# A change to a kernel

A Trainium2 kernel in Tile. Each change is traced through the code before it is run; then its result is given, and at the end why.

## The inputs

From the reference program:

~~~python
D_MODEL = 2048
BATCH = 1
SEQ = 512
DEPTH = 1
N_META = 16
EPS = 1e-6
D_MIX = D_MODEL
GLA_WIDTH = D_MIX // 4
GLA_HEADS = 4
GLA_DV = GLA_WIDTH // GLA_HEADS
GLA_DK = GLA_DV // 2
GLA_RANK = 16
GLA_TAU = 16.0
GLA_CHUNK = 64
DIFF_WIDTH = D_MIX // 4
DIFF_HEADS = 4
DIFF_DV = DIFF_WIDTH // DIFF_HEADS
DIFF_DQK = DIFF_DV // 2
Q_BLOCK = 128
N_BUCKETS = 32
MAX_DISTANCE = 128
SSD_WIDTH = D_MIX // 2
SSD_HEADDIM = 64
SSD_HEADS = SSD_WIDTH // SSD_HEADDIM
SSD_GROUPS = 2
SSD_STATE = 128
SSD_CONV = 5
SSD_CHUNK = 128
SSD_CONV_DIM = SSD_WIDTH + 2 * SSD_GROUPS * SSD_STATE
IN_SIZES = (
    GLA_HEADS * GLA_DK, GLA_HEADS * GLA_DK, GLA_WIDTH, GLA_WIDTH, 2 * GLA_RANK,
    2 * DIFF_HEADS * DIFF_DQK, 2 * DIFF_HEADS * DIFF_DQK, DIFF_WIDTH, DIFF_WIDTH,
    SSD_WIDTH, SSD_CONV_DIM, 2 * SSD_HEADS,
)
IN_TOTAL = sum(IN_SIZES)
kernel_name = 'hybrid_gla_diffattn_ssd_encoder'
_first_inputs = setup_inputs
_narrow_inputs = setup_inputs
~~~

The reference program's inputs, by name, type and shape:

~~~text
x: float32 [1, 512, 2048]
meta_tokens: float32 [16, 2048]
rel_bias: float32 [32, 4]
final_norm_w: float32 [2048]
norm_w: float32 [1, 2048]
w_in: float32 [1, 2048, 6208]
w_out: float32 [1, 2048, 2048]
gla_wa2: float32 [1, 2, 16, 256]
gla_ba: float32 [1, 2, 256]
gla_norm_w: float32 [1, 128]
diff_lambda: float32 [1, 4, 64]
diff_norm_w: float32 [1, 128]
conv_w: float32 [1, 5, 1536]
conv_b: float32 [1, 1536]
ssd_A_log: float32 [1, 2, 16]
ssd_dt_bias: float32 [1, 2, 16]
ssd_D: float32 [1, 16]
ssd_norm_w: float32 [1, 1024]
~~~

## The kernel

This version passes the check below.

~~~python
from contextlib import ExitStack
import math
import concourse.bass as bass
import concourse.tile as tile
from concourse import mybir
from concourse._compat import with_exitstack
F32 = mybir.dt.float32
F32R = mybir.dt.float32r
U32 = mybir.dt.uint32
AF = mybir.ActivationFunctionType
ALU = mybir.AluOpType
AX = mybir.AxisListType
PSUM = bass.MemoryType.PSUM
DRAM = bass.MemoryType.DRAM
P = 128
NM = 16
S = 512
L = NM + S
HA = NM + 2 * P
HB = L - HA
HL = L // 2
D = 2048
KT = D // P
EPS = 1e-6
NC = 4
C_GQ, C_GK, C_GV, C_GG, C_CODE = 0, 256, 512, 1024, 1536
C_DQ, C_DK, C_DV, C_DG = 1568, 2080, 2592, 3104
C_Z, C_X, C_B, C_C, C_DT = 3616, 4640, 5664, 5920, 6176
NTAB = 1040
LAMBDA_INIT = 0.8 - 0.6 * math.exp(-0.3 * 0)
M_ID, M_LE, M_GE, M_ONE, M_DU, M_GT, M_LT, M_LEC, M_GEC = range(9)
def mm(nc, out, lhsT, rhs, start=True, stop=True):
    nc.tensor.matmul(out, lhsT=lhsT, rhs=rhs, start=start, stop=stop)
@with_exitstack
def encoder_kernel(ctx, tc, x, meta, rel_bias, final_norm_w, norm_w, w_in, w_out, gla_wa2, gla_ba,
                   gla_norm_w, diff_lambda, diff_norm_w, conv_w, conv_b, A_log, dt_bias, ssd_D,
                   ssd_norm_w, masks, umask, onehot, pick, out):
    nc = tc.nc
    ctx.enter_context(nc.allow_low_precision(reason="operands split exactly into two float32r parts"))
    ctx.enter_context(nc.allow_non_contiguous_dma(reason="small parameter rows"))
    const = ctx.enter_context(tc.tile_pool(name="const", bufs=1))
    upool = ctx.enter_context(tc.tile_pool(name="upool", bufs=1))
    wpool = ctx.enter_context(tc.tile_pool(name="wpool", bufs=2))
    wk = ctx.enter_context(tc.tile_pool(name="wk", bufs=1))
    small = ctx.enter_context(tc.tile_pool(name="small", bufs=4))
    dram = ctx.enter_context(tc.tile_pool(name="dram", bufs=1, space=DRAM))
    ps_m = ctx.enter_context(tc.tile_pool(name="ps_m", bufs=4, space=PSUM))
    ps_b = ctx.enter_context(tc.tile_pool(name="ps_b", bufs=4, space=PSUM))
    def pm():
        return ps_m.tile([P, 512], F32, name="pm", tag="pm")
    def pb():
        return ps_b.tile([P, 512], F32, name="pb", tag="pb")
    BUFS = {"ya": 12, "o": 8, "st": 12, "ev": 4, "w": 8}
    def slot(tag, shape=None, dt=F32, name=None):
        return wk.tile(shape or [P, 532], dt, name=name or tag, tag=tag, bufs=BUFS[tag])
    def cpy(out, in_, **kw):
        nc.scalar.activation(out, in_, AF.Copy, **kw)
    tt = nc.vector.tensor_tensor
    ts_ = nc.vector.tensor_scalar
    stt = nc.vector.scalar_tensor_tensor
    gtt = nc.gpsimd.tensor_tensor
    xv = x.rearrange("b (t p) d -> (b t) p d", p=P)
    xt = {}
    def load_x(t):
        for j in range(4):
            xt[t, j] = slot("ya" if t < 2 else "o", [P, 512], name="xt")
            nc.sync.dma_start(xt[t, j], xv[t][:, j * 512:(j + 1) * 512])
    warm = const.tile([P, 1], F32, name="warm")
    nc.vector.memset(warm, 0.0)
    nc.scalar.activation(warm, warm, AF.Exp)
    for i in range(2):
        mt = wpool.tile([P, 1024], F32, name="mt", tag="whi" if i else "wlo")
        nc.sync.dma_start(mt[0:NM], meta[:, i * 1024:(i + 1) * 1024])
        for j in range(2):
            xt[4, 2 * i + j] = mt[:, j * 512:(j + 1) * 512]
    load_x(0)
    mtile = const.tile([P, 5, P], F32, name="masks")
    nc.sync.dma_start(mtile[:, M_ID], masks[M_ID])
    ident = mtile[:, M_ID, :]
    load_x(1)
    vecs = slot("st", [92, P], name="vecs")
    nc.sync.dma_start(vecs[0:16], norm_w.rearrange("o (k p) -> (o k) p", p=P))
    nc.sync.dma_start(vecs[16:76], conv_w.rearrange("o k (j p) -> (o k j) p", p=P))
    nc.sync.dma_start(vecs[76:88], conv_b.rearrange("o (j p) -> (o j) p", p=P))
    nc.sync.dma_start(vecs[88:92].rearrange("h (z k) -> h z k", z=2),
                        gla_ba.rearrange("o z (h k) -> (o h) z k", h=4))
    mhalf = const.tile([P, 8], F32, name="mhalf")
    nc.gpsimd.memset(mhalf, -0.5)
    def rstd(ss, n, cols, rows=P):
        v = small.tile([P, 8], F32, name="rs_v", tag="rs_v")
        r = small.tile([P, 8], F32, name="rs_r", tag="rs_r")
        ts_(v[0:rows, 0:cols], ss, 1.0 / n, EPS, ALU.mult, ALU.add)
        gtt(r[0:rows, 0:cols], v[0:rows, 0:cols], mhalf[0:rows, 0:cols], ALU.pow)
        return r
    def wtile(shape, dt, name, tag):
        if tag is None:
            return wpool.tile(shape, dt, name=name, tag=name)
        return slot(tag, shape, dt, name=name)
    def wsplit(parts, shape, raw_tag=None, tag=None):
        raw = wtile(shape, F32, "wraw", raw_tag)
        for dst, src in parts(raw):
            nc.sync.dma_start(dst, src)
        hi = wtile(shape, F32R, "whi", tag)
        lo = wtile(shape, F32R, "wlo", tag)
        with tc.high_priority():
            cpy(hi, raw)
            tt(lo, raw, hi.bitcast(F32), ALU.subtract)
        return hi, lo
    win = w_in.rearrange("o (k p) c -> p (o k) c", p=P)
    wout = w_out.rearrange("o (k p) c -> p (o k) c", p=P)
    def t1_weights(c0, nk, tag):
        out_ = []
        for k0 in range(0, KT, 8):
            raw = wpool.tile([P, 8, P], F32, name="wraw")
            nc.sync.dma_start(raw, win[:, k0:k0 + 8, c0:c0 + P])
            for i in range(0, 8, nk):
                hi = slot(tag, [P, nk, P], F32R, name="whi")
                lo = slot(tag, [P, nk, P], F32R, name="wlo")
                cpy(hi, raw[:, i:i + nk])
                tt(lo, raw[:, i:i + nk], hi.bitcast(F32), ALU.subtract)
                out_.append((hi, lo))
        return out_
    def t1_half(acc, ws, hf):
        nk = KT // len(ws)
        o, us = (acc[0][:, 0:HA], slice(0, HA)) if hf == 0 else (acc[1][:, 0:HB], slice(HA, L))
        for k in range(KT):
            hi, lo = ws[k // nk]
            for n, (wt, ur) in enumerate(((hi, uh[k]), (hi, ul[k]), (lo, uh[k]))):
                mm(nc, o, wt[:, k % nk, :], ur[:, us], k == 0 and n == 0, k == KT - 1 and n == 2)
    def t1(cols, tokens=True):
        acc = (pm(), pm()) if tokens else (pm(),)
        for kc in range(2):
            ks = slice(kc * 8, kc * 8 + 8)
            c0 = cols[0][0]
            hi, lo = wsplit(lambda raw: [(raw, win[:, ks, c0:c0 + P])], [P, 8, P])
            for kk in range(8):
                k = kc * 8 + kk
                for n, (wt, ur) in enumerate(((hi, uh[k]), (hi, ul[k]), (lo, uh[k]))):
                    first = k == 0 and n == 0
                    last = k == KT - 1 and n == 2
                    if tokens:
                        mm(nc, acc[0][:, 0:HA], wt[:, kk, :], ur[:, 0:HA], first, last)
                        mm(nc, acc[1][:, 0:HB], wt[:, kk, :], ur[:, HA:L], first, last)
                    else:
                        mm(nc, acc[0], wt[:, kk, :], ur[:, NM:L], first, last)
        return acc if tokens else acc[0]
    def take(dst, acc, rows=slice(0, P), **kw):
        cpy(dst[rows, 0:HA], acc[0][rows, 0:HA], **kw)
        cpy(dst[rows, HA:L], acc[1][rows, 0:HB], **kw)
    def t2(src, c0, ah, al, off, order=tuple(range(KT)), nk=2):
        acc = [pm() for _ in range(NC)]
        for n in range(0, KT, nk):
            k0 = order[n]
            hi, lo = wsplit(lambda raw: [(raw, src[:, k0:k0 + nk, c0:c0 + 512])], [P, nk, 512])
            for t in range(NC):
                ts = slice(off + t * P, off + (t + 1) * P)
                for kk in range(nk):
                    k = k0 + kk
                    first = n == 0 and kk == 0
                    last = n == KT - nk and kk == nk - 1
                    mm(nc, acc[t], ah[k][:, ts], hi[:, kk, :], first, False)
                    mm(nc, acc[t], ah[k][:, ts], lo[:, kk, :], False, False)
                    mm(nc, acc[t], al[k][:, ts], hi[:, kk, :], False, last)
        return acc
    def v4(ap):
        return ap.rearrange("p (a b) -> p a b", a=4)
    uh = [upool.tile([P, L], F32R, name=f"uh{k}", tag=f"uh{k}") for k in range(KT)]
    ul = [upool.tile([P, L], F32R, name=f"ul{k}", tag=f"ul{k}") for k in range(KT)]
    b_w = t1_weights(C_B, 4, "st")
    comb_w = []
    for k0 in (0, 8):
        raw = slot("ev", [P, 8, 64], name="wraw")
        for i, c0 in enumerate((C_CODE, C_DT)):
            nc.sync.dma_start(raw[:, :, 32 * i:32 * i + 32], win[:, k0:k0 + 8, c0:c0 + 32])
        w_ = wpool.tile([P, 8, P], F32R, name="whi")
        cpy(w_[:, :, 0:64], raw)
        tt(w_[:, :, 64:P], raw, w_[:, :, 0:64].bitcast(F32), ALU.subtract)
        comb_w.append(w_)
    load_x(2)
    load_x(3)
    def comb_half(acc, hf):
        o, us = (acc[0][:, 0:HA], slice(0, HA)) if hf == 0 else (acc[1][:, 0:HB], slice(HA, L))
        for k in range(KT):
            for n, ur in enumerate((uh[k], ul[k])):
                mm(nc, o, comb_w[k // 8][:, k % 8, :], ur[:, us], k == 0 and n == 0, k == KT - 1 and n == 1)
    vt = const.tile([P, 92], F32, name="vt")
    pv = pb()
    nc.tensor.transpose(pv[:, 0:92], vecs, ident[0:92, 0:92])
    nc.vector.tensor_copy(vt, pv[:, 0:92])
    nw = vt[:, 0:16]
    gba = vt[:, 88:92]
    def normalize(t):
        rows = NM if t == 4 else P
        ss = small.tile([P, 1], F32, name="ss")
        ssq = small.tile([P, 5], F32, name="ssq", bufs=5)
        nc.gpsimd.memset(ssq[:, 4:5], EPS)
        for j in range(4):
            scr = slot("w")
            if j < (2 if t < 2 else 3):
                nc.scalar.activation(scr[0:rows, 0:512], xt[t, j][0:rows], AF.Square, scale=D ** -0.5,
                                     accum_out=ssq[0:rows, j:j + 1])
            else:
                nc.vector.tensor_tensor_reduce(scr[0:rows, 0:512], xt[t, j][0:rows], xt[t, j][0:rows], 1.0 / D, 0.0,
                                               ALU.mult, ALU.add, ssq[0:rows, j:j + 1])
        nc.vector.tensor_reduce(ss[0:rows], ssq[0:rows], AX.X, ALU.add)
        r = small.tile([P, 1], F32, name="r")
        gtt(r[0:rows], ss[0:rows], mhalf[0:rows, 0:1], ALU.pow)
        for j in range(4):
            if j == 3:
                cpy(xt[t, j][0:rows], xt[t, j][0:rows], scale=r[0:rows, 0:1])
            else:
                ts_(xt[t, j][0:rows], xt[t, j][0:rows], r[0:rows, 0:1], None, ALU.mult)
    def features(parts, us):
        for k in range(KT):
            pt = pb()
            n = 0
            for t in parts:
                rows = NM if t == 4 else P
                nc.tensor.transpose(pt[:, n:n + rows], xt[t, k // 4][0:rows, (k % 4) * P:(k % 4 + 1) * P],
                                    ident[0:rows, 0:rows])
                n += rows
            cpy(uh[k][:, us], pt[:, 0:n], scale=nw[:, k:k + 1])
            stt(ul[k][:, us], pt[:, 0:n], nw[:, k:k + 1], uh[k][:, us].bitcast(F32), ALU.mult, ALU.subtract)
    for t in (4, 0, 1):
        normalize(t)
    features((4, 0, 1), slice(0, HA))
    comb_ps, b_ps = (pm(), pm()), (pm(), pm())
    t1_half(b_ps, b_w, 0)
    comb_half(comb_ps, 0)
    for t in (2, 3):
        normalize(t)
    features((2, 3), slice(HA, L))
    t1_half(b_ps, b_w, 1)
    comb_half(comb_ps, 1)
    ut = const.tile([P, P], U32, name="umask")
    nc.sync.dma_start(ut, umask)
    row32 = const.tile([P, 80], F32, name="row32")
    nc.sync.dma_start(row32[:, 0:32], dt_bias.rearrange("o z h -> o (z h)").broadcast_to([P, 32]))
    nc.sync.dma_start(row32[:, 32:64], A_log.rearrange("o z h -> o (z h)").broadcast_to([P, 32]))
    nc.sync.dma_start(row32[:, 64:80], ssd_D.broadcast_to([P, 16]))
    gn = const.tile([P, 2, P], F32, name="gn")
    nc.sync.dma_start(gn[:, 0], gla_norm_w.broadcast_to([P, P]))
    nc.sync.dma_start(gn[:, 1], diff_norm_w.broadcast_to([P, P]))
    ts_(gn[:, 0], gn[:, 0], 0.5, None, ALU.mult)
    ts_(gn[:, 1], gn[:, 1], 1.0 - LAMBDA_INIT, 0.5, ALU.mult, ALU.mult)
    nc.sync.dma_start(mtile[:, 1:5], masks[1:5].rearrange("m p q -> p m q"))
    mstr = slot("w", [P, 4, P], name="mstr")
    nc.sync.dma_start(mstr, masks[5:9].rearrange("m p q -> p m q"))
    pks = slot("w", [P, 32], name="pks")
    nc.sync.dma_start(pks, pick.rearrange("p z h -> p (z h)"))
    pkr = const.tile([P, 32], F32R, name="pkr")
    cpy(pkr, pks)
    cwx = const.tile([P, 5, 8], F32, name="cwx")
    cwb = const.tile([P, 5, 4], F32, name="cwb")
    cvv = vt[:, 16:76].rearrange("p (k j) -> p k j", j=12)
    cbb = const.tile([P, 12], F32, name="cbb")
    ts_(cwx, cvv[:, :, 0:8], 0.25, None, ALU.mult)
    ts_(cwb, cvv[:, :, 8:12], 0.5, None, ALU.mult)
    ts_(cbb[:, 0:8], vt[:, 76:84], 0.25, None, ALU.mult)
    ts_(cbb[:, 8:12], vt[:, 84:88], 0.5, None, ALU.mult)
    comb = const.tile([P, L], F32, name="comb")
    for acc, us, n in ((comb_ps[0], slice(0, HA), HA), (comb_ps[1], slice(HA, L), HB)):
        cpy(comb[0:64, us], acc[64:P, 0:n])
        tt(comb[0:64, us], acc[0:64, 0:n], comb[0:64, us], ALU.add)
    ptd = pb()
    for c in range(NC):
        nc.tensor.transpose(ptd[:, c * P:c * P + 64], comb[0:64, NM + c * P:NM + (c + 1) * P], ident[0:64, 0:64])
    ptm = pb()
    nc.tensor.transpose(ptm[0:NM, 0:64], comb[0:64, 0:NM], ident[0:64, 0:64])
    dts = slot("w", [P, 3, 5, 32], name="dts")
    dtx, sp_e, sp_u = dts[:, 0], dts[:, 1], dts[:, 2]
    nc.gpsimd.memset(dtx, 0.0)
    tt(dtx[:, 0:4], v4(ptd)[:, :, 32:64], row32[:, None, 0:32].broadcast_to([P, 4, 32]), ALU.add)
    tt(dtx[0:NM, 4], ptm[0:NM, 32:64], row32[0:NM, 0:32], ALU.add)
    sp_l = slot("w", [P, 5, 32], name="sp_l")
    dtt = const.tile([P, 5, 32], F32, name="dtt")
    nc.scalar.activation(sp_e, dtx, AF.Abs)
    nc.scalar.activation(sp_e, sp_e, AF.Exp, scale=-1.0)
    ts_(sp_u, sp_e, 1.0, None, ALU.add)
    nc.scalar.activation(sp_l, sp_u, AF.Ln)
    stt(sp_e, sp_u, -1.0, sp_e, ALU.add, ALU.subtract)
    nc.scalar.activation(sp_u, sp_l, AF.Exp, scale=-1.0)
    tt(sp_e, sp_e, sp_u, ALU.mult)
    tt(sp_l, sp_l, sp_e, ALU.subtract)
    stt(dtt, dtx, 0.0, sp_l, ALU.max, ALU.add)
    ea = const.tile([P, 32], F32, name="ea")
    nc.scalar.activation(ea, row32[:, 32:64], AF.Exp)
    at = const.tile([P, 5, 32], F32, name="at")
    stt(at, dtt, -1.0, ea[:, None, :].broadcast_to([P, 5, 32]), ALU.mult, ALU.mult)
    pd = pb()
    for j, (m, z) in enumerate(((M_GT, 0), (M_LE, 0), (M_LT, 1), (M_GE, 1), (M_ONE, 0), (M_ONE, 1))):
        mm(nc, pd[:, j * 64:(j + 1) * 64], mstr[:, m - M_GT] if m >= M_GT else mtile[:, m, :],
           at[:, 0:4, z * 16:z * 16 + 16])
    mm(nc, pd[0:NM, 384:400], mstr[0:NM, 0, 0:NM], at[0:NM, 4, 0:16])
    dec = const.tile([P, 6, 4, 16], F32, name="dec")
    nc.scalar.activation(dec.rearrange("p a b c -> p (a b c)"), pd[:, 0:384], AF.Exp)
    Xs = const.tile([P, 2, 4, 16], F32, name="Xs")
    px = pb()
    for z in range(2):
        mm(nc, px[:, z * 64:(z + 1) * 64], mstr[:, 2 + z], at[:, 0:4, z * 16:z * 16 + 16])
    ts_(Xs[:, 0].rearrange("p c h -> p (c h)"), px[:, 0:64], -1.0, None, ALU.mult)
    nc.vector.tensor_copy(Xs[:, 1].rearrange("p c h -> p (c h)"), px[:, 64:128])
    Xr = slot("w", [P, S], F32R, name="Xr")
    for z in range(2):
        px = pb()
        for c in range(NC):
            mm(nc, px[0:32, c * P:(c + 1) * P], at[:, c, :], mstr[:, 2 + z])
        zs = slice(32 * z, 32 * z + 32)
        cpy(Xr[zs], px[0:32])
        tt(Xr[64 + 32 * z:96 + 32 * z], px[0:32], Xr[zs].bitcast(F32), ALU.subtract)
    xem = const.tile([NM, 16], F32, name="xem")
    nc.scalar.activation(xem, pd[0:NM, 384:400], AF.Exp)
    tt(xem, xem, dtt[0:NM, 4, 0:16], ALU.mult)
    xef = const.tile([P, 2, 4, 16], F32, name="xef")
    tt(xef[:, 0], dtt[:, 0:4, 0:16], dec[:, 0], ALU.mult)
    tt(xef[:, 1], dtt[:, 0:4, 16:32], dec[:, 2], ALU.mult)
    dtd = const.tile([P, 4, 16], F32, name="dtd")
    tt(dtd, dtt[:, 0:4, 0:16], dtt[:, 0:4, 16:32], ALU.subtract)
    def conv_tile(j, tag, cps=None):
        if cps is None:
            cps = t1([(C_X + j * P, P, 0)])
        xp = slot("ev", name="xp")
        nc.gpsimd.memset(xp[:, 0:2], 0.0)
        nc.gpsimd.memset(xp[:, 530:532], 0.0)
        take(xp[:, 2:530], cps)
        cw = cwx[:, :, j] if j < 8 else cwb[:, :, j - 8]
        acc = slot(tag, [P, L], name="acc")
        ts_(acc, xp[:, 0:L], cw[:, 0:1], cbb[:, j:j + 1], ALU.mult, ALU.add)
        for k in range(1, 5):
            stt(acc, xp[:, k:k + L], cw[:, k:k + 1], acc, ALU.mult, ALU.add)
        th = slot("ev", [P, L], name="th")
        nc.scalar.activation(th, acc, AF.Tanh, scale=2.0 if j < 8 else 1.0)
        stt(acc, th, 1.0, acc, ALU.add, ALU.mult)
        return acc
    def hb(ap):
        return ap[:, :, None].broadcast_to([ap.shape[0], ap.shape[1], 64])
    def h3(ap):
        return ap.rearrange("p (h d) -> p h d", d=64)
    def bc(ap):
        return ap[:, :, None].broadcast_to([P, 4, P])
    scd = const.tile([P, 2, NC], F32, name="scd")
    dfac = const.tile([P, NC, 16], F32, name="dfac")
    yacc = {}
    def ssd_decay(g):
        em = []
        for h in range(g * 8, g * 8 + 8):
            dtm = slot("w", [P, 4, P], name="dtm")
            gtt(dtm, mtile[:, None, M_LE, :].broadcast_to([P, 4, P]), bc(dtd[:, :, h]), ALU.mult)
            gtt(dtm, dtm, bc(dtt[:, 0:4, 16 + h]), ALU.add)
            sg = slot("w", [P, 4, P], name="sg")
            for z in range(2):
                px = pb()
                mm(nc, px, pkr[:, z * 16 + h:z * 16 + h + 1].broadcast_to([P, P]), Xr)
                for c in range(NC):
                    if z == 0:
                        nc.scalar.activation(sg[:, c], px[:, c * P:(c + 1) * P], AF.Identity, bias=Xs[:, 0, c, h:h + 1])
                    else:
                        stt(sg[:, c], px[:, c * P:(c + 1) * P], Xs[:, 1, c, h:h + 1], sg[:, c], ALU.subtract, ALU.min)
            m = slot("ya", [P, 4, P], name="m")
            nc.scalar.activation(m, sg, AF.Exp)
            tt(m, m, dtm, ALU.mult)
            em.append(m)
        return em
    def halves(src, hi, lo):
        cpy(hi, src)
        tt(lo, src, hi.bitcast(F32), ALU.subtract)
    def mm3(out, a, b):
        mm(nc, out, a[0], b[0], True, False)
        mm(nc, out, a[0], b[1], False, False)
        mm(nc, out, a[1], b[0], False, True)
    def ssd_group(g, em):
        BT = conv_tile(8 + g, "st", b_ps if g == 0 else None)
        CT = conv_tile(10 + g, "st")
        xfs = [conv_tile(4 * g + j, "o") for j in range(4)]
        G8 = slice(g * 8, g * 8 + 8)
        G8b = slice(16 + g * 8, 24 + g * 8)
        def cs(c):
            return slice(0, NM) if c == 4 else slice(NM + c * P, NM + (c + 1) * P)
        Bt = [slot("st", [P, 4, P], F32R, name="Bt") for _ in range(2)]
        pt = pb()
        for c in range(NC):
            nc.tensor.transpose(pt[:, c * P:(c + 1) * P], BT[:, cs(c)], ident)
        halves(v4(pt), *Bt)
        CTs = [slot("st", [P, L], F32R, name="CTs") for _ in range(2)]
        halves(CT, *CTs)
        Btm = small.tile([NM, P], F32, name="Btm", bufs=2)
        pt = pb()
        nc.tensor.transpose(pt[0:NM, 0:P], BT[:, 0:NM], ident)
        nc.vector.tensor_copy(Btm, pt[0:NM, 0:P])
        sc = slot("st", [P, 4, P], name="sc")
        pt = pb()
        for c in range(NC):
            mm(nc, pt[:, c * P:(c + 1) * P], BT[:, cs(c)], CT[:, cs(c)])
        cpy(sc, v4(pt))
        for c in range(NC):
            junk = small.tile([P, P], F32, name="junk", bufs=2)
            nc.vector.tensor_tensor_reduce(junk, sc[:, c], ident, 1.0, 0.0, ALU.mult, ALU.add, scd[:, g, c:c + 1])
            stt(dfac[:, c, G8], dtt[:, c, G8b], scd[:, g, c:c + 1], row32[:, 64 + g * 8:72 + g * 8],
                ALU.mult, ALU.add)
        xk = {}
        for c in (4, 0, 1, 2, 3):
            rows = NM if c == 4 else P
            pt = pb()
            for j in range(4):
                nc.tensor.transpose(pt[0:rows, j * P:(j + 1) * P], xfs[j][:, cs(c)], ident)
            xk[c] = slot("st", [P, 512], name="xk")
            cpy(xk[c][0:rows], pt[0:rows])
        for c in range(NC):
            py = pb()
            for i, m in enumerate(em):
                if c == 0:
                    tt(m, m, sc, ALU.mult)
                for hh in (slice(0, 64), slice(64, P)):
                    mm(nc, py[hh, i * 64:(i + 1) * 64], m[:, c, hh], xk[c][:, i * 64:(i + 1) * 64])
            ys = slot("o" if g else "ya", [P, 512], name="ya")
            yacc[g, c] = ys
            gtt(h3(ys), h3(xk[c]), hb(dfac[:, c, G8]), ALU.mult)
            tt(ys, py, ys, ALU.add)
        def state(z, c, S0):
            rows = NM if c == 4 else P
            xe = slot("w", [P, 512], name="xe")
            fac = xem[:, G8] if c == 4 else xef[:, z, c, G8]
            gtt(h3(xe[0:rows]), h3(xk[c][0:rows]), hb(fac), ALU.mult)
            p_ = pb()
            if c == 4:
                mm(nc, p_, Btm, xe[0:rows])
            else:
                xs = [slot("w", [P, 512], F32R, name="xs") for _ in range(2)]
                halves(xe, *xs)
                mm3(p_, [b_[:, c] for b_ in Bt], xs)
            Sn = slot("w", [P, 512], name="Sn")
            if S0 is None:
                cpy(Sn, p_)
            else:
                gtt(h3(Sn), h3(S0), hb(dec[:, 4 + z, c, G8]), ALU.mult)
                tt(Sn, p_, Sn, ALU.add)
            return Sn
        def yoff(z, c, S0):
            p_ = pb()
            Ss = [slot("w", [P, 512], F32R, name="Ss") for _ in range(2)]
            halves(S0, *Ss)
            mm3(p_, [c_[:, cs(c)] for c_ in CTs], Ss)
            t_ = slot("w", [P, 512], name="yo")
            tt(h3(t_), h3(p_), hb(dec[:, 1 + 2 * z, c, G8]), ALU.mult)
            gtt(yacc[g, c], yacc[g, c], t_, ALU.add)
        Sf = state(0, 4, None)
        Sb = state(1, 3, None)
        for i in range(4):
            yoff(0, i, Sf)
            if i < 3:
                Sf = state(0, i, Sf)
                yoff(1, 2 - i, Sb)
            if i < 2:
                Sb = state(1, 2 - i, Sb)
    for g in range(2):
        ssd_group(g, ssd_decay(g))
    def tok(acc, tag, cuts, name):
        vf = slot("ev", [P, L], name="vf")
        take(vf, acc)
        main, rest = cuts
        pt = pb()
        for c in range(4):
            nc.tensor.transpose(pt[:, c * P:(c + 1) * P], vf[:, main + c * P:main + (c + 1) * P], ident)
        v = slot(tag, [P, 4, P], name=name)
        nc.vector.tensor_copy(v, v4(pt))
        pt = pb()
        nc.tensor.transpose(pt[0:NM, 0:P], vf[:, rest:rest + NM], ident)
        vm = small.tile([NM, P], F32, name=name + "m", bufs=4 if name == "vd" else 2)
        nc.vector.tensor_copy(vm, pt[0:NM, 0:P])
        return v, vm
    wa = const.tile([32, 4, P], F32, name="wa")
    nc.gpsimd.memset(wa, 0.0)
    for z in range(2):
        nc.gpsimd.dma_start(wa[16 * z:16 * z + 16, :, 64 * z:64 * z + 64],
                            gla_wa2[:, z].rearrange("o r (h k) -> (o r) h k", h=4))
    F, B = slice(0, 64), slice(64, 128)
    og = [slot("o", [P, 512], name="og") for _ in range(NC)]
    def flat(tl):
        return tl.rearrange("p c t -> p (c t)")
    def decays(h, reset):
        t_ = slot("w", [P, L], name="gt")
        G = slot("w", [P, L], name="G")
        for hf in range(2):
            hs = slice(hf * HL, (hf + 1) * HL)
            pg = pb()
            mm(nc, pg[:, 0:HL], wa[:, h, :], comb[0:32, hs])
            nc.scalar.activation(t_[:, hs], pg[:, 0:HL], AF.Abs, bias=gba[:, h:h + 1])
            ts_(G[:, hs], pg[:, 0:HL], gba[:, h:h + 1], 0.0, ALU.add, ALU.min)
        nc.scalar.activation(t_, t_, AF.Exp, scale=-1.0)
        nc.scalar.activation(t_, t_, AF.Ln, bias=1.0)
        X = slot("w", [P, L], name="X")
        tt(G, G, t_, ALU.subtract)
        nc.vector.tensor_tensor_scan(X, reset, G, 0.0, ALU.mult, ALU.add)
        Xx = v4(X[:, NM:L])
        tot = small.tile([P, 4], F32, name="tot", tag="tot")
        mid = small.tile([P, 4], F32, name="mid", tag="mid")
        sin = small.tile([P, 4], F32, name="sin", tag="sin")
        gdec = small.tile([P, 4], F32, name="gdec", tag="gdec")
        zr = small.tile([P, 4], F32, name="zr", tag="zr")
        nc.vector.tensor_copy(tot, Xx[:, :, 127])
        nc.vector.tensor_copy(mid[F], Xx[F, :, 63])
        ts_(mid[B], Xx[B, :, 63], -1.0, None, ALU.mult)
        tt(X[B], G[B], X[B], ALU.subtract)
        nc.vector.tensor_copy(sin[F], mid[F])
        tt(sin[B], mid[B], tot[B], ALU.add)
        nc.scalar.activation(sin, sin, AF.Exp, scale=1.0 / 16)
        nc.scalar.activation(gdec, tot, AF.Exp, scale=1.0 / 16)
        nc.vector.tensor_copy(zr[F], tot[F])
        nc.gpsimd.memset(zr[B], 0.0)
        E = [slot("st", [P, 4, P], name=f"E{i}") for i in range(3)]
        tt(E[0], Xx, bc(mid), ALU.subtract)
        tt(E[2], bc(zr), Xx, ALU.subtract)
        nc.scalar.activation(E[1], E[0], AF.Exp, scale=-1.0 / 16)
        nc.scalar.activation(E[0], E[0], AF.Exp, scale=1.0 / 16)
        nc.scalar.activation(E[2], E[2], AF.Exp, scale=1.0 / 16)
        Em = small.tile([64, NM], F32, name="Em", tag="Em")
        tt(Em, X[F, NM - 1:NM].broadcast_to([64, NM]), X[F, 0:NM], ALU.subtract)
        nc.scalar.activation(Em, Em, AF.Exp, scale=1.0 / 16)
        return E, Em, sin, gdec
    def gla_decays(p):
        reset = slot("w", [P, L], name="reset")
        nc.gpsimd.memset(reset, 1.0)
        nc.gpsimd.memset(reset[:, 0:1], 0.0)
        for c in range(NC):
            nc.gpsimd.memset(reset[:, NM + c * P:NM + c * P + 1], 0.0)
        return [decays(2 * p + i, reset) for i in range(2)]
    def gla_pair(p, dd):
        kps = t1([(C_GK + p * P, P, 0)])
        kf = slot("ev", [P, L], name="kf")
        take(kf, kps)
        qps = t1([(C_GQ + p * P, P, 0)], tokens=False)
        qf = slot("ev", [P, S], name="qf")
        cpy(qf, qps, scale=0.125)
        kout = []
        for i in range(2):
            E, Em, sin, gdec = dd[i]
            hr = slice(64 * i, 64 * i + 64)
            kd = slot("w", [P, L], name="kd")
            for z in (F, B):
                cpy(kd[z], kf[hr])
            tt(flat(E[1]), flat(E[1]), kd[:, NM:L], ALU.mult)
            tt(flat(E[2]), flat(E[2]), kd[:, NM:L], ALU.mult)
            tt(Em, Em, kd[F, 0:NM], ALU.mult)
            pt = pb()
            for c in range(4):
                nc.tensor.transpose(pt[:, c * P:(c + 1) * P], E[2][:, c], ident)
            ko = slot("w", [P, 4, P], name="ko")
            cpy(ko, v4(pt))
            pt = pb()
            nc.tensor.transpose(pt[0:NM, 0:64], Em, ident[0:64, 0:64])
            km = small.tile([NM, 64], F32, name="km", bufs=2)
            nc.vector.tensor_copy(km, pt[0:NM, 0:64])
            kout.append((ko, km))
        for i in range(2):
            E = dd[i][0]
            qd = slot("w", [P, S], name="qd")
            for z in (F, B):
                cpy(qd[z], qf[64 * i:64 * i + 64])
            tt(flat(E[0]), flat(E[0]), qd, ALU.mult)
        after = gla_decays(1) if p == 0 else None
        for i in range(2):
            h = 2 * p + i
            E, Em, sin, gdec = dd[i]
            ko, km = kout[i]
            v, vm = tok(t1([(C_GV + h * P, P, 0)]), "ya", (NM, 0), "gv")
            Sp = slot("w", [P, 4, P], name="Sp")
            nc.gpsimd.memset(Sp[B, 3], 0.0)
            pt = pb()
            mm(nc, pt[0:64, 0:P], km, vm)
            nc.vector.tensor_copy(Sp[F, 0], pt[0:64, 0:P])
            pc = pb()
            for c in range(4):
                mm(nc, pc[:, c * P:(c + 1) * P], ko[:, c], v[:, c])
            for c in range(3):
                stt(Sp[F, c + 1], Sp[F, c], gdec[F, c:c + 1], pc[F, c * P:(c + 1) * P], ALU.mult, ALU.add)
            for c in (3, 2, 1):
                stt(Sp[B, c - 1], Sp[B, c], gdec[B, c:c + 1], pc[B, c * P:(c + 1) * P], ALU.mult, ALU.add)
            tt(Sp, Sp, bc(sin), ALU.mult)
            pf_, pk_ = pb(), pb()
            H0, H1 = slice(0, 64), slice(64, 128)
            for c in range(4):
                pf, pk = pf_[:, c * P:(c + 1) * P], pk_[:, c * P:(c + 1) * P]
                mm(nc, pf[:, H1], E[1][F, c], E[0][F, c, H1])
                mm(nc, pk[H0, H0], E[1][B, c, H0], E[0][B, c, H0])
                mm(nc, pk[H1, H1], E[1][B, c, H1], E[0][B, c, H1])
                mm(nc, pf[H0, H0], E[1][F, c, H0], E[0][F, c, H0])
                mm(nc, pf[H1, H0], E[1][B, c, H1], E[0][B, c, H0])
            A = slot("w", [P, 4, P], name="A")
            tt(A, v4(pf_), mtile[:, None, M_DU, :].broadcast_to([P, 4, P]), ALU.mult)
            for hh in (H0, H1):
                nc.vector.copy_predicated(A[hh, :, hh], ut[hh, None, hh].broadcast_to([64, 4, 64]),
                                          v4(pk_[hh])[:, :, hh])
            po = pb()
            for c in range(4):
                mm(nc, po[:, c * P:(c + 1) * P], A[:, c], v[:, c], True, False)
                mm(nc, po[:, c * P:(c + 1) * P], E[0][:, c], Sp[:, c], False, True)
            ss = small.tile([P, 4], F32, name="ssd4")
            for c in range(4):
                junk = small.tile([P, P], F32, name="junk", bufs=2)
                nc.scalar.activation(junk, po[:, c * P:(c + 1) * P], AF.Square, accum_out=ss[:, c:c + 1])
            r = rstd(ss, P, 4)
            for c in range(4):
                ts_(og[c][:, h * P:(h + 1) * P], po[:, c * P:(c + 1) * P], r[:, c:c + 1], None, ALU.mult)
        return after
    dd = gla_decays(0)
    def silu2(g):
        th = slot("ev", [P, 512], name="th")
        nc.scalar.activation(th, g, AF.Tanh, scale=0.5)
        stt(th, th, 1.0, g, ALU.add, ALU.mult)
        return th
    for g in range(2):
        snw = slot("st", [P, 512], name="snw")
        nc.gpsimd.dma_start(snw, ssd_norm_w[:, g * 512:(g + 1) * 512].broadcast_to([P, 512]))
        acc = t2(win, C_Z + g * 512, uh, ul, NM)
        for c in range(NC):
            s_ = silu2(acc[c])
            y = yacc[g, c]
            tt(y, y, s_, ALU.mult)
            ss = small.tile([P, 1], F32, name="ss")
            nc.scalar.activation(s_, y, AF.Square, accum_out=ss)
            r = rstd(ss, 512, 1)
            stt(y, y, r[:, 0:1], snw, ALU.mult, ALU.mult)
    gla_pair(1, gla_pair(0, dd))
    rb = const.tile([32, 4], F32, name="rb")
    nc.gpsimd.dma_start(rb, rel_bias)
    tabd = dram.tile([4, NTAB], F32, name="tabd")
    for i in range(0, NTAB, 512):
        n = min(512, NTAB - i)
        oh = slot("w", [32, 512], name="oh")
        nc.gpsimd.dma_start(oh[:, 0:n], onehot[:, i:i + n])
        p_ = pb()
        mm(nc, p_[0:4, 0:n], rb, oh[:, 0:n])
        tb = slot("w", [4, 512], name="tb")
        nc.vector.tensor_copy(tb[:, 0:n], p_[0:4, 0:n])
        nc.gpsimd.dma_start(tabd[:, i:i + n], tb[:, 0:n])
    tabr = dram.tile([4, P, NTAB], F32, name="tabr")
    for h in range(4):
        nc.gpsimd.dma_start(tabr[h], tabd[h:h + 1, :].broadcast_to([P, NTAB]))
    lp = slot("w", [P, 4, 64], name="lp")
    nc.gpsimd.dma_start(lp.rearrange("p a b -> p (a b)"),
                        diff_lambda.rearrange("o a b -> o (a b)").broadcast_to([P, 256]))
    ls = const.tile([P, 4], F32, name="ls")
    for i in range(2):
        tt(lp[:, 2 * i], lp[:, 2 * i], lp[:, 2 * i + 1], ALU.mult)
        nc.vector.tensor_reduce(ls[:, i:i + 1], lp[:, 2 * i], AX.X, ALU.add)
    nc.scalar.activation(ls[:, 0:2], ls[:, 0:2], AF.Exp)
    stt(ls[:, 2:3], ls[:, 1:2], -LAMBDA_INIT, ls[:, 0:1], ALU.add, ALU.subtract)
    nlam = ls[:, 2:3]
    vd = [tok(t1([(C_DV + h * P, P, 0)]), "ya", (0, 512), "vd") for h in range(4)]
    od = [slot("ya", [P, 512], name="od") for _ in range(NC)]
    def attention(h):
        bt = wk.tile([P, 912], F32, name="bt", tag="bt", bufs=1)
        r0 = tabr[h, 0:1, 0:1]
        nc.gpsimd.dma_start(bt, bass.AP(tensor=r0.tensor, offset=r0.offset + 127, ap=[[NTAB - 1, P], [1, 912]]))
        kps = t1([(C_DK + h * P, P, 0)])
        kh = [slot("st", [P, L], F32R, name="kh") for _ in range(2)]
        kl = [slot("st", [P, L], F32R, name="kl") for _ in range(2)]
        AB = [(slice(64 * i, 64 * i + 64), slice(64 - 64 * i, 128 - 64 * i)) for i in range(2)]
        for i, (a, b) in enumerate(AB):
            for ps, us, n in ((kps[0], slice(0, HA), HA), (kps[1], slice(HA, L), HB)):
                for r_ in (a, b):
                    cpy(kh[i][r_, us], ps[a, 0:n])
                    tt(kl[i][r_, us], ps[a, 0:n], kh[i][a, us].bitcast(F32), ALU.subtract)
        qps = t1([(C_DQ + h * P, P, 0)], tokens=False)
        qs = [slot("st", [P, S], F32R, name="qs") for _ in range(2)]
        for i, (a, b) in enumerate(AB):
            cpy(qs[i][a], qps[a], scale=0.125)
            stt(qs[i][b], qps[a], 0.125, qs[i][a].bitcast(F32), ALU.mult, ALU.subtract)
        return bt, kh, kl, qs
    def softmax(h, b, src):
        bt, kh, kl, qs = src
        bs = slice(b * P, (b + 1) * P)
        sm = small.tile([P, 8], F32, name="sm")
        pr = []
        for i in range(2):
            p = slot("w", [P, L], name="p")
            for hf in range(2):
                hs = slice(hf * HL, (hf + 1) * HL)
                ps = pb()
                mm(nc, ps[:, 0:HL], qs[i][:, bs], kh[i][:, hs], True, False)
                mm(nc, ps[:, 0:HL], qs[i][:, bs], kl[i][:, hs], False, True)
                b0 = P * (3 - b) + hf * HL
                nc.vector.tensor_tensor_reduce(p[:, hs], ps[:, 0:HL], bt[:, b0:b0 + HL], 1.0, -3.0e38,
                                               ALU.add, ALU.max, sm[:, 2 * hf + i:2 * hf + i + 1])
            pr.append(p)
        tt(sm[:, 4:6], sm[:, 0:2], sm[:, 2:4], ALU.max)
        ts_(sm[:, 4:6], sm[:, 4:6], -1.0, None, ALU.mult)
        for i in range(2):
            nc.scalar.activation(pr[i], pr[i], AF.Exp, bias=sm[:, 4 + i:5 + i], accum_out=sm[:, 6 + i:7 + i])
        rr = small.tile([P, 4], F32, name="rr")
        nc.vector.reciprocal(rr[:, 0:2], sm[:, 6:8])
        stt(rr[:, 2:3], rr[:, 1:2], nlam, sm[:, 6:7], ALU.mult, ALU.mult)
        stt(pr[0], pr[1], rr[:, 2:3], pr[0], ALU.mult, ALU.add)
        return pr[0], rr
    def values(h, b, w_, rr):
        v, vm = vd[h]
        pt = pb()
        for c in range(4):
            nc.tensor.transpose(pt[:, c * P:(c + 1) * P], w_[:, c * P:(c + 1) * P], ident)
        wT = slot("w", [P, 512], name="wT")
        cpy(wT, pt)
        po = pb()
        nc.tensor.transpose(po[0:NM, 128:256], w_[:, 512:528], ident)
        wT2 = small.tile([NM, P], F32, name="wT2", bufs=2)
        nc.vector.tensor_copy(wT2, po[0:NM, 128:256])
        for c in range(4):
            mm(nc, po[:, 0:P], wT[:, c * P:(c + 1) * P], v[:, c], c == 0, False)
        mm(nc, po[:, 0:P], wT2, vm, False, True)
        junk = small.tile([P, P], F32, name="junk", bufs=2)
        ss = small.tile([P, 1], F32, name="ss")
        nc.scalar.activation(junk, po[:, 0:P], AF.Square, scale=rr[:, 0:1], accum_out=ss)
        r = rstd(ss, P, 1)
        ts_(od[b][:, h * P:(h + 1) * P], po[:, 0:P], r[:, 0:1], rr[:, 0:1], ALU.mult, ALU.mult)
    pend = None
    for h in range(4):
        src = attention(h)
        for b in range(NC):
            w_, rr = softmax(h, b, src)
            if pend:
                values(*pend)
            pend = (h, b, w_, rr)
    values(*pend)
    for o_, i, col in ((og, 0, C_GG), (od, 1, C_DG)):
        for c in range(NC):
            gtt(v4(o_[c]), v4(o_[c]), gn[:, i][:, None, :].broadcast_to([P, 4, P]), ALU.mult)
        acc = t2(win, col, uh, ul, NM)
        for c in range(NC):
            s_ = silu2(acc[c])
            tt(o_[c], o_[c], s_, ALU.mult)
    korder = tuple(range(8, 16)) + tuple(range(0, 4)) + tuple(range(4, 8))
    mh, ml = [None] * KT, [None] * KT
    for k in korder:
        pt = pb()
        for c in range(NC):
            src, j = (og[c], k) if k < 4 else ((od[c], k - 4) if k < 8 else (yacc[(k - 8) // 4, c], k % 4))
            nc.tensor.transpose(pt[:, c * P:(c + 1) * P], src[:, j * P:(j + 1) * P], ident)
        mh[k] = upool.tile([P, S], F32R, name=f"mh{k}", tag=f"uh{k}")
        ml[k] = upool.tile([P, S], F32R, name=f"ml{k}", tag=f"ul{k}")
        cpy(mh[k], pt)
        tt(ml[k], pt, mh[k].bitcast(F32), ALU.subtract)
    hx, fw = {}, []
    for b in range(4):
        f = slot("st", [P, 512], name="fw")
        nc.scalar.dma_start(f, final_norm_w.rearrange("(o d) -> o d", o=1)[:, b * 512:(b + 1) * 512].broadcast_to([P, 512]))
        fw.append(f)
        for t in range(NC):
            hx[t, b] = slot("ya" if b < 2 else "o", [P, 512], name="hx")
            nc.scalar.dma_start(hx[t, b], xv[t][:, b * 512:(b + 1) * 512])
    hss = const.tile([P, 4, 5], F32, name="hss")
    nc.gpsimd.memset(hss[:, :, 3], EPS)
    ov = out.rearrange("(t p) d -> t p d", p=P)
    def residual(t, b, acc):
        tt(hx[t, b], acc, hx[t, b], ALU.add)
        junk = slot("ev", [P, 512], name="junk")
        nc.scalar.activation(junk, hx[t, b], AF.Square, scale=D ** -0.5, accum_out=hss[:, t, b:b + 1])
    def out_products(o, t, k, hi, lo, first, last):
        ts = slice(t * P, (t + 1) * P)
        mm(nc, o, mh[k][:, ts], hi, first, False)
        mm(nc, o, mh[k][:, ts], lo, False, False)
        mm(nc, o, ml[k][:, ts], hi, False, last)
    for b in range(3):
        acc = t2(wout, b * 512, mh, ml, 0, korder)
        for t in range(NC):
            residual(t, b, acc[t])
        for t in range(NC):
            gtt(hx[t, b], hx[t, b], fw[b], ALU.mult)
    acc = [pm() for _ in range(NC)]
    kept = []
    nc.vector.tensor_reduce(hss[:, :, 4], hss[:, :, 0:4], AX.X, ALU.add)
    for n in range(0, KT, 2):
        k0 = korder[n]
        if n in (8, 10):
            ws = [(k, *wsplit(lambda raw: [(raw, wout[:, k:k + 1, 1536:2048])], [P, 1, 512], None, "w"))
                  for k in (k0, k0 + 1)]
            ws = [(k, hi[:, 0, :], lo[:, 0, :]) for k, hi, lo in ws]
        else:
            hi, lo = wsplit(lambda raw: [(raw, wout[:, k0:k0 + 2, 1536:2048])], [P, 2, 512])
            ws = [(k0 + i, hi[:, i, :], lo[:, i, :]) for i in range(2)]
        if n >= 8:
            kept += ws
            continue
        for t in range(NC):
            for k, hi, lo in ws:
                out_products(acc[t], t, k, hi, lo, k == korder[0], False)
    for t in range(NC):
        for k, hi, lo in kept:
            out_products(acc[t], t, k, hi, lo, False, k == korder[-1])
        with tc.high_priority():
            tt(hx[t, 3], acc[t], hx[t, 3], ALU.add)
            junk = slot("ev", [P, 512], name="junk")
            ss = small.tile([P, 1], F32, name="ss")
            nc.vector.tensor_tensor_reduce(junk, hx[t, 3], hx[t, 3], 1.0 / D, hss[:, t, 4:5], ALU.mult, ALU.add, ss)
            r = small.tile([P, 1], F32, name="r")
            gtt(r, ss, mhalf[:, 0:1], ALU.pow)
            cpy(hx[t, 0], hx[t, 0], scale=r[:, 0:1])
            cpy(hx[t, 1], hx[t, 1], scale=r[:, 0:1])
            ts_(hx[t, 2], hx[t, 2], r[:, 0:1], None, ALU.mult)
            stt(hx[t, 3], hx[t, 3], r[:, 0:1], fw[3], ALU.mult, ALU.mult)
            for b in (2, 0, 3, 1):
                nc.sync.dma_start(ov[t][:, b * 512:(b + 1) * 512], hx[t, b])
_INS = ['x', 'meta_tokens', 'rel_bias', 'final_norm_w', 'norm_w', 'w_in', 'w_out', 'gla_wa2', 'gla_ba',
        'gla_norm_w', 'diff_lambda', 'diff_norm_w', 'conv_w', 'conv_b', 'ssd_A_log', 'ssd_dt_bias',
        'ssd_D', 'ssd_norm_w']
def _consts():
    import numpy as np
    i = np.arange(P)
    r, c = i[:, None], i[None, :]
    masks = np.stack([r == c, r <= c, r >= c, r + c >= 0, r + c >= 0, r > c, r < c,
                      (r <= c) * 1.0 - (r < 64), (r >= c) * 1.0 - (r >= 64)]).astype(np.float32)
    masks[M_DU] = 1.0 + np.eye(P, dtype=np.float32)
    umask = (r > c).astype(np.uint32)
    rel = np.arange(NTAB) - (S + NM - 1)
    n = np.abs(rel)
    nf = np.maximum(n, 1).astype(np.float32)
    large = 8 + (np.log(nf / np.float32(8)) / np.float32(math.log(16.0)) * np.float32(8)).astype(np.int32)
    large = np.minimum(large, 15)
    bucket = np.where(rel > 0, 16, 0) + np.where(n < 8, n, large)
    onehot = (np.arange(32)[:, None] == bucket[None, :]).astype(np.float32)
    pick = np.zeros((P, 2, 16), np.float32)
    for z in range(2):
        for h in range(16):
            pick[48 * z + h, z, h] = pick[64 + 48 * z + h, z, h] = 1.0
    return {'masks': masks, 'umask': umask, 'onehot': onehot, 'pick': pick}
def build(arrays):
    import concourse.bacc as bacc
    nc = bacc.Bacc("TRN2", target_bir_lowering=False, num_devices=1)
    args = [nc.dram_tensor(k, v.shape, mybir.dt.from_np(v.dtype), kind="ExternalInput").ap()
            for k, v in arrays.items()]
    args.append(nc.dram_tensor("out_0_dram", (S, D), F32, kind="ExternalOutput").ap())
    with tile.TileContext(nc, schedule_with_timeline_sim=True) as tc:
        encoder_kernel(tc, *args)
    return nc
def kernel(**inputs):
    import numpy as np
    from concourse.bass_utils import run_bass_kernel_spmd
    arrays = {f"in_{k}_dram": np.ascontiguousarray(inputs[k]) for k in _INS}
    arrays.update({f"in_{k}_dram": v for k, v in _consts().items()})
    nc = build(arrays)
    r = run_bass_kernel_spmd(nc, [arrays], core_ids=[0])
    return r.results[0]["out_0_dram"].reshape(1, S, D)
~~~

## The check

Each version is built for the chip and then run in the instruction-level simulator with its race detector on. The run must end, and the outputs must be finite and agree with the reference within bounds. A version can fail by a data race, a semaphore race, a deadlock, NaN or inf, wrong values, a read of memory that it has not written, or a refusal by the build. The simulator fills memory that was never written with NaN and refuses most reads of bytes that still belong to an earlier tile. Tile gives a tile its slot at its first write; tiles of one tag take their slots in the order in which the code first writes them, while other ready work may be reordered; a deadlock over slots is found when the kernel is built. The race detector takes semaphore waits and drains, with what follows from them, as order. Queue order serves between TensorE's matmuls and transposes, except in the row-tile case below; on another engine it does not order a compute instruction's write after an earlier compute instruction's read, whatever the distance. It also counts as data races, when nothing orders them, two engines on one PSUM bank and 32-partition quadrant, reads included; two matmuls from different row tiles of one tiling mode into one bank and quadrant; and two Pool instructions in which different Q7 cores both read or both write the same 16 partitions, the cores being counted from each operand's start partition. A wait on an engine's compute instruction covers its earlier compute instructions. Most reads of SBUF or PSUM bytes last written under another tensor's name are refused, padding included.

## Change 1, to the kernel above

~~~diff
--- before.py
+++ after.py
@@ -580,13 +580,13 @@
             H0, H1 = slice(0, 64), slice(64, 128)
             for c in range(4):
                 pf, pk = pf_[:, c * P:(c + 1) * P], pk_[:, c * P:(c + 1) * P]
-                mm(nc, pf[:, H1], E[1][F, c], E[0][F, c, H1])
-                mm(nc, pk[H0, H0], E[1][B, c, H0], E[0][B, c, H0])
-                mm(nc, pk[H1, H1], E[1][B, c, H1], E[0][B, c, H1])
-                mm(nc, pf[H0, H0], E[1][F, c, H0], E[0][F, c, H0])
-                mm(nc, pf[H1, H0], E[1][B, c, H1], E[0][B, c, H0])
+                for out_, z, m, n in ((pf, F, H0, H1), (pf, F, H1, H1), (pk, B, H0, H0), (pk, B, H1, H0),
+                                      (pf, F, H0, H0), (pk, B, H1, H1)):
+                    mm(nc, out_[m, n], E[1][z, c, m], E[0][z, c, n])
             A = slot("w", [P, 4, P], name="A")
-            tt(A, v4(pf_), mtile[:, None, M_DU, :].broadcast_to([P, 4, P]), ALU.mult)
+            tt(A[H0], v4(pf_[H0]), mtile[H0, None, M_DU, :].broadcast_to([64, 4, P]), ALU.mult)
+            tt(A[H1, :, H1], v4(pf_[H1])[:, :, H1], mtile[H1, None, M_DU, H1].broadcast_to([64, 4, 64]), ALU.mult)
+            cpy(A[H1, :, H0], v4(pk_[H1])[:, :, H0])
             for hh in (H0, H1):
                 nc.vector.copy_predicated(A[hh, :, hh], ut[hh, None, hh].broadcast_to([64, 4, 64]),
                                           v4(pk_[hh])[:, :, hh])
~~~

### Trace

1. The diff has one hunk, in the `c` loop of `gla_pair` and just after it.
- Five matmuls become six 64×64 ones: `pf[:, H1]` is split into `pf[H0,H1]` and `pf[H1,H1]`; the B-row product moves from `pf[H1,H0]` to `pk[H1,H0]`; the order changes.
- The whole `tt(A, v4(pf_), ...)` becomes a VectorE `tt` into `A[H0]`, a VectorE `tt` into `A[H1,:,H1]` and a ScalarE `cpy` of `pk_[H1]`, columns H0, into `A[H1,:,H0]`. The `copy_predicated` loop stays. No new tile or tag.

2. The matmuls by hand, `out_[m, n] = E[1][z,c,m].T @ E[0][z,c,n]`. F is partitions 0-63 and B is 64-127, so z picks the row tile. For c=0:
- pf partitions 0-63, columns 64-127, F
- pf 64-127, columns 64-127, F
- pk 0-63, columns 0-63, B
- pk 64-127, columns 0-63, B
- pf 0-63, columns 0-63, F
- pk 64-127, columns 64-127, B

c=1 adds 128 to the columns; c=3 spans 384-511, inside the 512-column tile. Each has K=64, M=64, N=64, with `lhsT` and `rhs` starting on the same partition (0 or 64) and output starting at 0 or 64. Legal shapes.

3. Do two row tiles write one bank and quadrant? The Trainium skill, "PSUM — Partial Sum Buffer", says different row tiles cannot use one bank at the same time and software must order them. In the tuple every `pf` entry has F and every `pk` entry has B. `pf_, pk_ = pb(), pb()` are two live tiles, each a full bank. The next writers in those banks belong to later `pb()` tiles, which get the slot after its readers finish. One row tile per bank closes this.

4. Do the written-bits spoil a block? `mm` defaults to `start=True, stop=True`, so each matmul overwrites its own block. The same page states that this flag clears bits, not data, so blocks written earlier in the bank keep their values. Nothing accumulates into `pf_` or `pk_`.

5. Does a read touch unwritten PSUM? `pf[H1,H0]` is no longer written, and `pk[H0,H1]` never is.
- `v4(pf_[H0])`: partitions 0-63, all 512 columns; written by entries 1 and 5 for every c.
- `v4(pf_[H1])[:, :, H1]`: entry 2.
- `v4(pk_[H1])[:, :, H0]`: entry 4.
- `v4(pk_[hh])[:, :, hh]`: entries 3 and 6.

Both holes lie outside all four patterns.

6. Is `A` fully written before `mm(nc, po[...], A[:, c], v[:, c], True, False)`? `A[H0]` covers all columns on 0-63; `A[H1,:,H1]` and `A[H1,:,H0]` cover 64-127. `copy_predicated` then alters the diagonal blocks `A[H0,:,H0]` and `A[H1,:,H1]`, both written first by the `tt` lines under the name `A`.

7. Values. `masks[M_DU] = 1.0 + np.eye(P)` is 2 on the diagonal and 1 elsewhere. `mtile[H0, None, M_DU, :]` gives rows 0-63 of it and `mtile[H1, None, M_DU, H1]` the lower diagonal block: the factors of the old whole-tile product. Block (H1,H0) has rows 64-127 and columns 0-63, no diagonal, factor 1, so a plain copy equals the old product. Its source is `E[1][B,c,H1].T @ E[0][B,c,H0]`, the operands of the removed `pf[H1, H0]` line. The two halves of `pf[:, H1]` use `E[1][F,c,H0]` and `E[1][F,c,H1]`, the two column halves of the old `lhsT`. The numbers agree.

8. Operand legality. Each `tt` has one PSUM input and one SBUF input, fp32, all starting on one partition: 0 for the first, 64 for the second. Shapes are [64,4,128] and [64,4,64] on all three operands. `cpy` is a ScalarE activation reading PSUM at partition 64 and writing SBUF at partition 64, [64,4,64]; ScalarE may read PSUM.

9. New engine pair on one bank. ScalarE's `cpy` reads `pk_` quadrants 2-3; VectorE's `copy_predicated` with `hh = H1` reads the same bank and quadrants, other columns. Reads against reads count as a race unless ordered. Both accesses go through the one pool tile `pk_`, outside any `tile_critical`, and Tile serializes same-bank accesses of two engines within a tensor, so the later `copy_predicated` waits on `cpy`. `cpy` itself waits on the matmuls into `pk_` by the read-after-write dependency. `pf_` is read by VectorE alone.

10. Neighbours and slots. ScalarE's `cpy` writes bytes of `A` disjoint from VectorE's. It depends only on earlier-coded work: the matmuls and the "w" slot of `A`. Tile count and first-write order (`pf_`, `pk_`, `A`, `po`) are unchanged for all four heads, so no slot cycle arises. The removed lines carried no hand-written wait.

11. No fault was found. The riskiest new access is `cpy(A[H1, :, H0], v4(pk_[H1])[:, :, H0])` beside VectorE's read of the same bank; `pf_, pk_ = pb(), pb()` makes `pk_` one tracked tile, which orders the pair. The version should pass.

Verdict before the run: it passes the check (chance of passing: 90 in 100).

### Result

The version passed the check. It also gave the right result on a Trainium2 chip.

## Why change 1 passed

A near version failed with a data race:

~~~text
PsumBankConflict: PSUM bank conflict (core 0): PE WRITE(pb_4166) and the earlier PE WRITE(pb_4166) both use PSUM bank 6, partitions 64-95, and nothing orders them: the earlier instruction is PE instruction #2319 and engine PE is only synchronized with PE instructions through #2278. PSUM collision: two Tensor Engine matmuls from different row tiles (stationary operands at SBUF partitions 0 and 64, tiling mode 64x64) write the same PSUM bank quadrant (partitions 64-127 and 64-127) without ordering. The PE array runs different row tiles of one tiling mode concurrently; on trn2 this is NRT error 1004 (PSUM_COLLISION) at 4 or more fp32 columns per matmul and silently wrong sums at 1-2 columns.
[cut]
~~~

From that version to this one:

~~~diff
--- before.py
+++ after.py
@@ -581,9 +581,11 @@
             for c in range(4):
                 pf, pk = pf_[:, c * P:(c + 1) * P], pk_[:, c * P:(c + 1) * P]
-                for out_, z, m, n in ((pf, F, H0, H1), (pf, F, H1, H1), (pk, B, H0, H0), (pf, B, H1, H0),
+                for out_, z, m, n in ((pf, F, H0, H1), (pf, F, H1, H1), (pk, B, H0, H0), (pk, B, H1, H0),
                                       (pf, F, H0, H0), (pk, B, H1, H1)):
                     mm(nc, out_[m, n], E[1][z, c, m], E[0][z, c, n])
             A = slot("w", [P, 4, P], name="A")
-            tt(A, v4(pf_), mtile[:, None, M_DU, :].broadcast_to([P, 4, P]), ALU.mult)
+            tt(A[H0], v4(pf_[H0]), mtile[H0, None, M_DU, :].broadcast_to([64, 4, P]), ALU.mult)
+            tt(A[H1, :, H1], v4(pf_[H1])[:, :, H1], mtile[H1, None, M_DU, H1].broadcast_to([64, 4, 64]), ALU.mult)
+            cpy(A[H1, :, H0], v4(pk_[H1])[:, :, H0])
             for hh in (H0, H1):
                 nc.vector.copy_predicated(A[hh, :, hh], ut[hh, None, hh].broadcast_to([64, 4, 64]),
~~~

The weak place is the split of `pf[:, H1]` into two 64×64 matmuls. The deciding rule stands in the message and in the Trainium skill, "PSUM — Partial Sum Buffer": matmuls from different row tiles of one tiling mode must not write one bank and quadrant unordered. `F` starts the stationary operand at partition 0, `B` at 64.

In the near version `(pf, F, H1, H1)` and `(pf, B, H1, H0)` both write partitions 64-127 of `pf_`. This is likely the pair named: one tile, pb_4166, stationary partitions 0 and 64, mode 64x64. Each writes 64 columns, above the 4 at which the message and the skill both give error 1004; a chip run of that version is not shown.

The entry `(pk, B, H1, H0)` prevents this: the three `pf` entries are all `F`, the three `pk` entries all `B`. `cpy(A[H1, :, H0], v4(pk_[H1])[:, :, H0])` fetches the moved block, whose mask factor is 1, and the split `tt` skips the unwritten `pf[H1, H0]`.

The original kernel also has a `B` write to `pf[H1, H0]`. There the only `F` write on partitions 64-127 is `pf[:, H1]`, with a 128-column stationary operand, likely another tiling mode, and `pf[H0, H0]` lies in other quadrants.

The trace in hindsight. Step 3 decided it: "every `pf` entry has F and every `pk` entry has B", exactly the property that the near version lacks. Step 11 ranked the `cpy` as the riskiest access, while the near version's run points to the row tiles of step 3. Step 9 rested on Tile's ordering of ScalarE and VectorE on `pk_`, which no printed line shows. The pass settles that the race detector found the pair ordered; it does not show which of the two waits. The chip run confirms the values of step 7.

To carry over. When a matmul is split into 64×64 pieces or moved between PSUM tiles, list for each bank and quadrant the start partition of the stationary operand of every writer in that tiling mode, and check that it is one value or that the writers with different values are ordered. Then check that each reader covers only blocks still written.
